# A change to a kernel

A Trainium2 kernel in raw Bass. Each change is traced through the code before it is run; then its result is given, and at the end why.

## The inputs

From the reference program:

~~~python
D_MODEL = 1024
BATCH = 1
SEQ = 256
DEPTH = 1
HEAD_DIM = 64
N_HEADS_TOTAL = D_MODEL // HEAD_DIM
N_HEADS_MOBA = N_HEADS_TOTAL // 2
N_HEADS_SWA = N_HEADS_TOTAL - N_HEADS_MOBA
N_KV_SWA = 2
GQA_GROUP = N_HEADS_SWA // N_KV_SWA
MIX_WIDTH = N_HEADS_TOTAL * HEAD_DIM
MOBA_BLOCK = 256
MOBA_TOPK = 3
MOBA_QCHUNK = 16
SWA_WINDOW = 128
N_BUCKETS = 32
MAX_DISTANCE = 128
D_FF = 4 * D_MODEL
EPS = 1e-6
W_A = N_HEADS_MOBA * HEAD_DIM
W_QB = N_HEADS_SWA * HEAD_DIM
W_KVB = N_KV_SWA * HEAD_DIM
D_IN = 3 * W_A + W_QB + 2 * W_KVB
MIX_WIDTH_2 = 256
CONV_K = 3
GMLP_GROUPS = 4
GMLP_CHUNK = 128
SB_HEADS = MIX_WIDTH_2 // HEAD_DIM
FOX_HEADS = MIX_WIDTH_2 // HEAD_DIM
Q_BLOCK = 128
N_BRANCH = 4
FFN_HIDDEN = -(-8 * D_MODEL // (3 * 256)) * 256
IN_SPLIT_SIZES = (MIX_WIDTH_2, MIX_WIDTH_2, MIX_WIDTH_2, 2 * MIX_WIDTH_2, MIX_WIDTH_2, MIX_WIDTH_2, MIX_WIDTH_2,
                  MIX_WIDTH_2, MIX_WIDTH_2, MIX_WIDTH_2, FOX_HEADS, N_BRANCH * D_MODEL)
def setup_inputs(seed=0):
    out = dict(first_inputs(seed))
    for name, value in second_inputs(seed + 1).items():
        if name != "x":
            out[name + "_2"] = value
    return out
def setup_inputs(seed=0):
    import zlib
    import numpy as np
    out = dict(_drawn_inputs(seed))
    spreads = {}
    factors = {'sinks': 6.327,
     'b1': 5.465,
     'b2': 8.0,
     'gmlp_ln_g_2': 6.344,
     'gmlp_ln_b_2': 26.21,
     'fox_q_norm_g_2': 8.0,
     'fox_k_norm_g_2': 8.0,
     'b_spatial_2': 3.483,
     'norm_ffn_g_2': 3.115}
    for name, (base, spread) in spreads.items():
        noise = np.random.default_rng([zlib.crc32(name.encode()), seed]).standard_normal(out[name].shape)
        drawn = base * np.exp(spread * noise) if base else spread * noise
        out[name] = __import__('jax').numpy.asarray(drawn.astype(out[name].dtype))
    for name, factor in factors.items():
        out[name] = (out[name] * factor).astype(out[name].dtype)
    return out
~~~

## The kernel

This version passes the check below. Parts that the changes do not touch are left out, as marked.

~~~python
import numpy as np
import concourse.bass as bass
from concourse import mybir
from contextlib import ExitStack
P = 128
ROWS = 256
RT = ROWS // P
D = 1024
KT = D // P
HD = 64
SCALE = HD ** -0.5
EPS = 1e-6
# ... lines 13 to 23 left out
D_FF = 4 * D
# ... lines 25 to 28 left out
RING = 4
# ... lines 30 to 40 left out
V_B1, V_NMIX, V_NFFN, V_CONV, V_GQ, V_GK, V_BSP, V_ROWS = 24, 56, 64, 72, 78, 79, 80, 84
C_SH1, C_SC1, C_G1, C_SH2, C_SC2, C_G2 = range(6)
# ... lines 43 to 45 left out
U_UP1 = U_OUT1 + KT
U_DOWN1 = U_UP1 + D_FF // P
# ... lines 48 to 60 left out
def first_stream():
    order = [("ada", i) for i in range(ADA_FIRST)]
    i = ADA_FIRST
    for u in range(U_UP1):
# ... lines 65 to 72 left out
def raw_place(u):
    if u < U_UP1:
        place = PLACE[("w", u)]
        return place % FIRST_RING, place // FIRST_RING + 1
    return u % RING, (u - U_UP1) // RING + 1
# ... lines 78 to 81 left out
F_PROJ1 = 15
F_UP1 = F_PROJ1 + D_FF // P
# ... lines 84 to 88 left out
X_PROJ1, X_UP1, X_PROJ2, X_OUT2, X_UP2 = range(5)
# ... lines 90 to 110 left out
def build_program(nc, a):
# ... lines 112 to 120 left out
    w_ada_rows = a["w_ada"][0]
# ... lines 122 to 132 left out
    with ctx:
        def sb(name, shape, dt=f32, scope=ctx):
            return scope.enter_context(nc.sbuf_tensor(name, shape, dt))
        def sem(name):
            return ctx.enter_context(nc.semaphore(name))
# ... lines 138 to 141 left out
        xT = sb("xT", [P, KT, 2 * ROWS], f32r)
        x = sb("x_rows", [P, RT, D])
        xr = sb("rows_tmp", [P, RT, D])
        tmpT = sb("tmpT", [P, 4, ROWS])
        act_t = sb("act_t", [P, 4, ROWS])
        val_t = sb("val_t", [P, 4, ROWS])
        vrows = sb("vrows", [V_EARLY, P])
        vrows2 = sb("vrows2", [V_ROWS - V_EARLY, P])
        vT = sb("vT", [P, V_ROWS])
        cT = sb("cT", [P, KT])
# ... lines 152 to 154 left out
        G1 = sb("G1", [P, D])
        G2 = sb("G2", [P, D])
        b2row = sb("b2row", [1, D])
# ... lines 158 to 200 left out
        with ExitStack() as s1:
            hid = sb("hid", [P, D_FF // P, 2 * ROWS], f32r, s1)
        with ExitStack() as s2:
# ... lines 204 to 207 left out
            ada_sum = sb("ada_sum", [P, 5 * D], f32, s2)
            raw_more = sb("raw_more", [P, FIRST_RING - RING, UNIT], f32, s2)
        with ExitStack() as s3:
            yT = sb("yT", [P, 8, 2 * ROWS], f32r, s3)
            sig = sb("sig", [P, RT, D], f32, s3)
# ... lines 213 to 225 left out
        merged = xr
        acc = [ctx.enter_context(nc.psum_tensor(f"acc{i}", [P, 512], f32)) for i in range(4)]
        aux = [ctx.enter_context(nc.psum_tensor(f"aux{i}", [P, 512], f32)) for i in range(4)]
        first_full = [sem(f"first_full{i}") for i in range(FIRST_RING)]
        raw_full = [sem(f"raw_full{i}") for i in range(RING)]
        rounded, split_ready, unit_done, rows_ready = sem("rounded"), sem("split_ready"), sem("unit_done"), sem("rows_ready")
        acc_free = sem("acc_free")
        ada_zeroed, ada_zeroed2, ada_bias, ada_bias2 = (sem(n) for n in ("ada_zeroed", "ada_zeroed2", "ada_bias", "ada_bias2"))
        ada_used, gain_scaled, g2_full, g2_used = (sem(n) for n in ("ada_used", "gain_scaled", "g2_full", "g2_used"))
        mod_psum, mod_summed, mod_ready = sem("mod_psum"), sem("mod_summed"), sem("mod_ready")
        shift_summed = sem("shift_summed")
        vec2_loaded, gain_loaded = sem("vec2_loaded"), sem("gain_loaded")
        gain2_loaded, late_loaded = sem("gain2_loaded"), sem("late_loaded")
        x_loaded, vec_loaded, misc_loaded = sem("x_loaded"), sem("vec_loaded"), sem("misc_loaded")
        bias_loaded = [sem("bias_loaded_moba"), sem("bias_loaded_window")]
        consts_made, relw_zeroed, relw_made = sem("consts_made"), sem("relw_zeroed"), sem("relw_made")
        vec_cols, vec_ready, c_ready = sem("vec_cols"), sem("vec_ready"), sem("c_ready")
        dist_done, dist_copied, dist_stored = sem("dist_done"), sem("dist_copied"), sem("dist_stored")
        bank_squared = sem("bank_squared")
        ss_ready, rstd_ready, normed, resid = sem("ss_ready"), sem("rstd_ready"), sem("normed"), sem("resid")
        nt_ready, tmpT_done, xT_ready = sem("nt_ready"), sem("tmpT_done"), sem("xT_ready")
        sums_inverted = sem("sums_inverted")
        scores, scored, exped, p_scaled = sem("scores"), sem("scored"), sem("exped"), sem("p_scaled")
        pt_psum, pt_copied, pv_done, mix_ready = sem("pt_psum"), sem("pt_copied"), sem("pv_done"), sem("mix_ready")
        nsink_made = sem("nsink_made")
# ... lines 251 to 256 stand in the diff
        f_e, f_l, logf_ready = sem("f_e"), sem("f_l"), sem("logf_ready")
        cum_psum, cum_ready, aug_made = sem("cum_psum"), sem("cum_ready"), sem("aug_made")
        z_copied, arg_made = sem("z_copied"), sem("arg_made")
        logf_psum, logf_copied = sem("logf_psum"), sem("logf_copied")
        ws_psum, ws_copied, ws_ready = sem("ws_psum"), sem("ws_copied"), sem("ws_ready")
        ln_stat, ln_rstd_ready, vn_ready, gmix_done, yb_ready, yb_psum = (sem(n) for n in ("ln_stat", "ln_rstd_ready", "vn_ready", "gmix_done", "yb_ready", "yb_psum"))
        y_ready = sem("y_ready")
        xc_ready, conv_ready = sem("xc_ready"), sem("conv_ready")
        fx_stat, fx_rstd_ready, fx_normed, fx_psum, fxT_ready = (sem(n) for n in ("fx_stat", "fx_rstd_ready", "fx_normed", "fx_psum", "fxT_ready"))
        z_psum, z_abs, z_exp, z_ln, sp_made, sp_masked = (sem(n) for n in ("z_psum", "z_abs", "z_exp", "z_ln", "sp_made", "sp_masked"))
        arg_psum, w_exped, w_masked, pvs_done, sb_ready, fox_ready = (sem(n) for n in ("arg_psum", "w_exped", "w_masked", "pvs_done", "sb_ready", "fox_ready"))
        dve_step, pool_step = sem("dve_step"), sem("pool_step")
        out_ready, out_done = sem("out_ready"), sem("out_done")
        block = ctx.enter_context(nc.Block())
        def slot_of(u):
            return u % RING
        def raw_slot(r):
            return raw[:, r, :] if r < RING else raw_more[:, r - RING, :]
        def col_src(w, col):
            return w[:, :, col:col + P]
        def proj1_col(k):
            if k < 8:
                return k * P
# ... lines 280 to 288 left out
        def _(sp):
# ... lines 290 to 301 left out
            for place, (kind, k) in enumerate(STREAM):
                slot_free(place)
                slot, done = raw_slot(place % FIRST_RING), first_full[place % FIRST_RING]
                if kind == "ada":
                    chunk, kt = divmod(k, KT)
                    sp.dma_start(slot, w_ada[:, kt, D * chunk:D * (chunk + 1)]).then_inc(done, 16)
# ... lines 308 to 313 left out
                if place == 0:
                    sp.wait_ge(ada_zeroed, 2)
                    sp.dma_start(ada_sum[0:1, 0:2 * D], a["b_ada"][:, 0:2 * D]).then_inc(ada_bias, 16)
# ... lines 317 to 319 left out
                if kind == "w" and k in BIAS_AFTER:
# ... lines 321 to 323 left out
                    for g in range(P // COPIES):
                        sp.dma_start(dbias[COPIES * g:COPIES * (g + 1), heads, :],
                                     bass.AP(tensor=bias_dram.tensor, offset=P - 1 - COPIES * g + N_MOBA * half * COPIES * DIST,
# ... lines 327 to 330 left out
                if (kind, k) == ("w", U_UP1 - 1):
# ... lines 332 to 340 left out
                    sp.wait_ge(g2_used, 1)
                    sp.dma_start(G2[0:1, :], a["b_ada"][:, D * C_G2:]).then_inc(g2_full, 16)
            sp.wait_ge(ada_used, ADA_UNITS)
            with sp.Fori(0, D_FF // P // RING) as i:
                for k in range(RING):
                    free(U_UP1 + RING * i + k)
                    sp.dma_start(slot8(U_UP1 + k), w1[:, :, bass.ds(RING * P * i + P * k, P)]).then_inc(full(U_UP1 + k), 16)
            sp.dma_start(xr[:, 1, :], norm_gains[3].partition_broadcast(P)).then_inc(gain2_loaded, 16)
            with sp.Fori(0, D_FF // P // RING) as i:
                for k in range(RING):
                    free(U_DOWN1 + RING * i + k)
                    sp.dma_start(raw[:, slot_of(U_DOWN1 + k), :], w2[bass.ds(RING * P * i + P * k, P), :])\
# ... lines 353 to 359 left out
            for n in range(N_BRANCH):
                u0 = U_GB + n * (KT + 2)
                for k in range(KT + 2):
                    free(u0 + k)
                    if k < KT:
                        src = w_in2_rows[P * k:P * (k + 1), C_GATE + D * n:C_GATE + D * (n + 1)]
# ... lines 366 to 371 left out
            with sp.Fori(0, FF2 // P // 2) as i:
                for k in range(RING):
                    free(U_UP2 + RING * i + k)
                    sp.dma_start(slot8(U_UP2 + k), w_up2[:, :, bass.ds(2 * P * i + FF2 * (k % 2) + P * (k // 2), P)])\
# ... lines 376 to 385 left out
        def _(pool):
# ... lines 387 to 391 left out
            def rsqrt(out, tmp, in_, scale, n, done):
                link(nc.gpsimd.tensor_scalar(tmp, in_, scale, EPS, ALU.mult, ALU.add))
                nc.gpsimd.tensor_tensor(out, tmp, mhalf[:, 0:n], ALU.pow).then_inc(done, 1)
            nc.gpsimd.memset(ada_sum[:, D * C_SC1:D * (C_SC1 + 1)], 0.0).then_inc(ada_zeroed, 1)
# ... lines 396 to 417 left out
            nc.gpsimd.memset(G2[:, :], 0.0).then_inc(g2_used, 1)
            for chunk in range(2, 5):
                nc.gpsimd.memset(ada_sum[:, D * chunk:D * (chunk + 1)], 0.0).then_inc(ada_zeroed2, 1)
            def norm_rstd(n, r):
                if n in (N_Y1, N_Y2):
                    pool.wait_ge(bank_squared, 4 * (N_Y1, N_Y2).index(n) + 2 * r + 2)
                    link(nc.gpsimd.tensor_tensor(ss[:, n, r, 0:1], ss[:, n, r, 0:1], ss[:, n, r, 1:2], ALU.add))
                else:
                    pool.wait_ge(ss_ready, SQUARE_ORDER.index((n, r)) + 1)
                rsqrt(rstd[:, n, r:r + 1], ms[:, n, r:r + 1], ss[:, n, r, 0:1], 1.0 / D, 1, rstd_ready)
# ... lines 428 to 431 left out
            sums = ada_sum[:, D * C_G1:D * (C_G1 + 1)]
            nc.gpsimd.tensor_tensor(sums, sums, G1[:, :], ALU.mult).then_inc(gain_scaled, 1)
# ... lines 434 to 436 left out
            pool.wait_ge(g2_used, KT + 1)
            pool.wait_ge(gain2_loaded, 16)
            nc.gpsimd.tensor_tensor(G2[:, :], G2[:, :], xr[:, 1, :], ALU.mult).then_inc(gain_scaled, 1)
# ... lines 440 to 469 left out
        def _(act):
            A = nc.scalar.activation
            def round_unit(full, raw_unit, wait_full, wait_free, s):
# ... lines 473 to 475 left out
                A(wh[:, s, :], raw_unit, ACT.Copy).then_inc(rounded, 1)
            def round_static(u):
                if u < U_END:
                    r, count = raw_place(u)
                    full = (first_full if u < U_UP1 else raw_full)[r]
# ... lines 481 to 484 left out
            junk = [t[:, :, :].rearrange("p a b -> p (a b)") for t in (act_t, val_t)]
            def square_rows(n, r):
                A(junk[r if n == N_IN1 else 1], x[:, r, :], ACT.Square, accum_out=ss[:, n, r, 0:1]).then_inc(ss_ready, 1)
            def square_banks(n, r, rows, u_last):
                for c in range(2):
# ... lines 490 to 494 left out
                    A(junk[0][:, 512 * c:512 * (c + 1)], acc[g][:, :], ACT.Square, accum_out=ss[:, n, r, c:c + 1])\
                        .then_inc(bank_squared, 1)
            def from_transposed(t, r, kts, scale, bias=None):
                for kt in kts:
# ... lines 499 to 505 left out
                    kw = {} if bias is None else {"bias": bias[:, kt:kt + 1]}
                    A(tmpT[:, kt % 4, P * r:P * (r + 1)], src, ACT.Identity, scale=scale[:, kt:kt + 1], **kw).then_inc(tmpT_done, 1)
            def from_transposed_plain(t, r):
                for half in range(2):
                    act.wait_ge(nt_ready, 4 * t + 2 * r + half + 1)
                    act.wait_ge(xT_ready, X_COUNT * t + (KT * r + 4 if half else 0))
                    A(tmpT[:, :, P * r:P * (r + 1)], aux[2 * r + half][:, :].rearrange("p (t n) -> p t n", t=4), ACT.Copy)\
                        .then_inc(tmpT_done, 4)
            def from_transposed_both(t, scale, bias, units):
                for kt in range(KT):
# ... lines 516 to 519 left out
                    A(tmpT[:, kt % 4, :], aux[kt // 2][:, ROWS * (kt % 2):ROWS * (kt % 2) + ROWS], ACT.Identity,
                      scale=scale[:, kt:kt + 1], bias=bias[:, kt:kt + 1]).then_inc(tmpT_done, 2)
# ... lines 522 to 528 left out
            A(cT[:, :], vT[:, V_C:V_C + KT], ACT.Silu).then_inc(c_ready, 1)
            act.wait_ge(ada_zeroed2, 3)
            act.dma_start(ada_sum[0:1, 2 * D:], a["b_ada"][:, 2 * D:5 * D]).then_inc(ada_bias2, 16)
# ... lines 532 to 538 left out
            late = [(V_B1, 32, a["b1"][0].rearrange("(t p) -> t p", p=P)),
# ... lines 540 to 552 left out
            A(dist_rows[:, :], aux[1][0:N_HEADS, 0:DIST], ACT.Copy).then_inc(dist_copied, 1)
            act.wait_ge(dist_copied, 1)
            act.dma_start(bias_dram, dist_rows[:, :].unsqueeze(1).to_broadcast([N_HEADS, COPIES, DIST])).then_inc(dist_stored, 16)
            for r in range(RT):
                act.wait_ge(rstd_ready, r + 1)
                A(xr[:, r, :], x[:, r, :], ACT.Copy, scale=rstd[:, N_IN1, r:r + 1]).then_inc(normed, 1)
            act.wait_ge(vec_cols, 2)
            A(vT[:, V_EARLY:], aux[2][:, 0:V_ROWS - V_EARLY], ACT.Copy).then_inc(vec_ready, 1)
            for kt in range(KT):
                act.wait_ge(mod_psum, kt // 4 + 1)
                A(junk[0][:, P * kt:P * (kt + 1)], acc[kt // 4][:, P * (kt % 4):P * (kt % 4 + 1)], ACT.Identity,
# ... lines 564 to 568 left out
            def leave_bank(k):
                act.wait_ge(unit_done, k + 1)
                bank = acc[k % 4]
                if k < 4:
                    A(qT[:, k, :], bank[:, 0:ROWS], ACT.Copy, scale=SCALE).then_inc(acc_free, 1)
                elif k < 8:
                    A(kT[:, k - 4, :], bank[:, 0:ROWS], ACT.Copy).then_inc(acc_free, 1)
                elif k == 11:
                    A(vall[:, 0, 0:W_A], acc[0][:, :], ACT.Copy)
                    A(vall[:, 1, 0:W_A], acc[1][:, :], ACT.Copy).then_inc(acc_free, 1)
                elif 12 <= k < 16:
                    A(qT[:, k - 8, :], bank[:, 0:ROWS], ACT.Copy, scale=SCALE).then_inc(acc_free, 1)
                elif k == 16:
                    for kv in range(N_KV):
                        for half in range(2):
                            ins = A(kT[HD * half:HD * (half + 1), 4 + kv, :], bank[HD * kv:HD * (kv + 1), 0:ROWS], ACT.Copy)
                    ins.then_inc(acc_free, 1)
                elif k == 17:
                    A(vall[:, :, W_A:], bank[:, 0:ROWS].rearrange("p (r n) -> p r n", r=RT), ACT.Copy).then_inc(acc_free, 1)
            def exp_head(h):
                for r in range(RT):
# ... lines 590 to 596 left out
                    A(probs[:, b, lo:lo + n], logits[:, b, lo:lo + n], ACT.Exp, bias=nmax[:, h, r:r + 1], scale=-1.0,
                      accum_out=lsum[:, h, r:r + 1]).then_inc(exped, 1)
            def scale_head(h):
                b = h % 2
                act.wait_ge(sums_inverted, h + 1)
                A(probs[:, b, 0:128], probs[:, b, 0:128], ACT.Copy, scale=rsum[:, h, 0:1])
                A(probs[:, b, 129:385], probs[:, b, 129:385], ACT.Copy, scale=rsum[:, h, 1:2]).then_inc(p_scaled, 1)
            def copy_probsT(h):
# ... lines 605 to 609 left out
                A(probsT[:, b, :], src[:, 0:384], ACT.Copy).then_inc(pt_copied, 1)
# ... lines 611 to 622 left out
                for k in PROJ_SLOTS.get(i, []):
                    leave_bank(k)
                if 1 <= i <= N_HEADS:
                    copy_probsT(i - 1)
            def gain_rows(g):
                for half in range(2):
                    act.wait_ge(g_psum, 2 * g + half + 1)
                    A((G1, G2)[g][:, 512 * half:512 * (half + 1)], aux[half][:, :], ACT.Copy).then_inc(g_ready, 1)
            round_static(U_UP1 + 1)
            gain_rows(0)
            square_banks(N_Y1, 0, ROWS_OUT1, U_UP1 - 1)
            act.wait_ge(resid, 1)
            square_rows(N_FF1, 0)
            square_banks(N_Y1, 1, ROWS_OUT1, U_UP1 - 1)
            sh2 = modT[:, M_SH2:M_SH2 + KT]
            from_transposed(X_UP1, 0, range(4), A2, sh2)
            act.wait_ge(resid, 2)
            square_rows(N_FF1, 1)
            round_static(U_UP1 + 2)
            from_transposed(X_UP1, 0, range(4, KT), A2, sh2)
            from_transposed(X_UP1, 1, range(KT), A2, sh2)
            with act.Fori(0, D_FF // P // RING) as i:
                for k in range(RING):
# ... lines 646 to 660 stand in the diff
            A(wspT[:, :, :], aux[2][:, :].rearrange("p (g t) -> p g t", g=4), ACT.Copy).then_inc(ws_copied, 1)
            act.wait_ge(late_loaded, 16 * 6)
            A(wfh[:, :, :], wf[:, :, :], ACT.Copy).then_inc(wf_split, 1)
            square_banks(N_Y2, 0, ROWS_DOWN1, U_PROJ2 - 1)
            round_static(U_PROJ2)
            act.wait_ge(resid, 3)
            square_rows(N_MIX, 0)
            round_static(U_PROJ2 + 1)
            square_banks(N_Y2, 1, ROWS_DOWN1, U_PROJ2 - 1)
            round_static(U_PROJ2 + 2)
            nmix = vT[:, V_NMIX:V_NMIX + KT]
            from_transposed(X_PROJ2, 0, range(KT), nmix)
            act.wait_ge(resid, 4)
            square_rows(N_MIX, 1)
            round_static(U_PROJ2 + 3)
            from_transposed(X_PROJ2, 1, range(KT), nmix)
            for k in range(22):
                if k >= 1:
                    round_static(U_PROJ2 + k + AHEAD)
                act.wait_ge(unit_done, U_PROJ2 + k + 1)
                if k == 3:
                    for r in range(RT):
                        A(gu[:, r, :], acc[r][:, :], ACT.Gelu_apprx_tanh).then_inc(acc_free, 1)
                elif 4 <= k < 6:
                    A(sbT[:, k - 4, :], acc[k - 2][:, 0:ROWS], ACT.Copy, scale=SCALE).then_inc(acc_free, 1)
                elif 6 <= k < 8:
                    A(sbT[:, k - 4, :], acc[k - 6][:, 0:ROWS], ACT.Copy).then_inc(acc_free, 1)
                elif k == 11:
                    for r in range(RT):
                        A(svq[:, r, :], acc[2 + r][:, :], ACT.Copy).then_inc(acc_free, 1)
                elif k == 15:
                    for r in range(RT):
                        A(fkv[:, r, :], acc[r][:, :], ACT.Copy).then_inc(acc_free, 1)
                elif 16 <= k < 20:
                    A(cbc[:, k - 16, :], acc[(2, 3, 0, 1)[k - 16]][:, 0:ROWS], ACT.Copy).then_inc(acc_free, 1)
            def softplus_parts(h):
# ... lines 697 to 704 left out
                A(buf, buf, ACT.Ln, bias=1.0).then_inc(z_ln, 1)
            for n in range(N_BRANCH):
                for k in range(KT + 2):
# ... lines 708 to 710 left out
                    if k == KT - 1:
                        for g in range(4):
# ... lines 713 to 720 left out
                            A(sig[:, g // 2, 512 * (g % 2):512 * (g % 2) + 512], acc[g][:, :], ACT.Sigmoid).then_inc(sig_done, 1)
                        round_static(U_GB + i + AHEAD)
                    for step, h in steps_at(ACT_STEPS, i):
                        if step == "LOGF":
                            act.wait_ge(f_psum, 1)
                            A(fraw[:, :], aux[1][0:4, 0:ROWS], ACT.Identity, bias=bf[:, :]).then_inc(f_added, 1)
# ... lines 727 to 731 left out
                            A(ft[:, :], ft[:, :], ACT.Ln, bias=1.0).then_inc(f_l, 1)
                        elif step == "CUM":
# ... lines 734 to 736 left out
                            A(cumq[0:4, 0:4:2, :], sums, ACT.Copy)
                            A(cumk[32:36, 0:4:2, :], sums, ACT.Copy, scale=-1.0)
                            A(cumq[64:68, 1:4:2, :], sums, ACT.Copy)
                            A(cumk[96:100, 1:4:2, :], sums, ACT.Copy, scale=-1.0).then_inc(cum_ready, 1)
                        elif step == "LOGT":
                            act.wait_ge(logf_psum, 1)
                            A(logf[:, :, :], aux[1][:, ROWS:ROWS + 8].rearrange("p (r h) -> p r h", r=RT), ACT.Copy)\
                                .then_inc(logf_copied, 1)
                        elif step == "FTQ" or step == "FTK":
                            s = int(step == "FTK")
                            act.wait_ge(fx_psum, s + 1)
                            gain = (gqs[:, 0:1], vT[:, V_GK:V_GK + 1])[s]
                            A(fT[:, 2 * s:2 * s + 2, :], aux[3 - s][:, :].rearrange("p (t n) -> p t n", t=2), ACT.Identity,
# ... lines 750 to 770 left out
            nffn = vT[:, V_NFFN:V_NFFN + KT]
# ... lines 772 to 776 left out
            with act.Fori(0, FF2 // P // 2) as i:
                for k in range(RING):
# ... lines 779 to 781 left out
                    A(act_t[:, k, :], acc[k][:, ROWS:], ACT.Copy).then_inc(part_copied, 1)
                    if k % 2 == 1:
                        act.wait_ge(acc_free, F_PROJ2 + RING * i + k)
                        A(act_t[:, k - 1, :], val_t[:, k - 1, :], ACT.Silu).then_inc(silu_done, 1)
# ... lines 786 to 788 left out
        def _(dve):
# ... lines 790 to 804 left out
            def normalise(n, r):
                dve.wait_ge(rstd_ready, RSTD_ORDER.index((n, r)) + 1)
                V.tensor_scalar(xr[:, r, :], x[:, r, :], rstd[:, n, r:r + 1], None, ALU.mult).then_inc(normed, 1)
            def split_columns(t, r, kts, n):
                for kt in kts[::n]:
                    dve.wait_ge(tmpT_done, X_COUNT * t + KT * r + kt + n)
                    src = tmpT[:, kt % 4:kt % 4 + n, P * r:P * (r + 1)]
                    hi, lo = (xT[:, kt:kt + n, o + P * r:o + P * (r + 1)] for o in (0, ROWS))
                    link(V.tensor_copy(hi, src))
                    V.tensor_tensor(lo, src, hi.bitcast(f32), ALU.subtract).then_inc(xT_ready, n)
            def split_both(t, units):
                for kt in range(0, KT, 2):
                    dve.wait_ge(tmpT_done, X_COUNT * t + 2 * kt + 4)
                    src, dst = tmpT[:, kt % 4:kt % 4 + 2, :], xT[:, kt:kt + 2, :]
# ... lines 819 to 822 left out
            def gated(n, r, c, gain):
                dve.wait_ge(bank_squared, 4 * (N_Y1, N_Y2).index(n) + 2 * r + c + 1)
                cols = slice(512 * c, 512 * (c + 1))
                ins = V.tensor_tensor(xr[:, r, cols], acc[2 * r + c][:, :], gain[:, cols], ALU.mult)
                if c == 1:
                    link(ins)
            def gated_residual(n, r):
                dve.wait_ge(rstd_ready, RSTD_ORDER.index((n, r)) + 1)
                V.scalar_tensor_tensor(out=x[:, r, :], in0=xr[:, r, :], scalar=rstd[:, n, r:r + 1], in1=x[:, r, :],
                                       op0=ALU.mult, op1=ALU.add).then_inc(resid, 1)
            def plain_residual(r, rows, u_last, half_done=None):
                for c in range(2):
# ... lines 835 to 840 left out
                    ins = V.tensor_tensor(xs, acc[g][:, :], xs, ALU.add)
# ... lines 842 to 845 left out
            V.memset(ada_sum[:, D * C_SH1:D * (C_SH1 + 1)], 0.0).then_inc(ada_zeroed, 1)
            V.memset(val_t[:, :, :], 0.0).then_inc(hid_ready, RING)
            dve.wait_ge(vec_cols, 1)
            V.tensor_copy(vT[:, 0:V_EARLY], aux[0][:, 0:V_EARLY]).then_inc(vec_ready, 1)
            dve.wait_ge(c_ready, 1)
            dve.wait_ge(ada_bias, 16)
            def ada(i):
# ... lines 853 to 857 left out
                sums = ada_sum[:, D * chunk:D * (chunk + 1)]
                V.scalar_tensor_tensor(out=sums, in0=raw_slot(place % FIRST_RING), scalar=cT[:, kt:kt + 1], in1=sums,
                                       op0=ALU.mult, op1=ALU.add).then_inc(ada_used, 1)
# ... lines 861 to 867 left out
            sum_columns(modT[:, M_SC1:M_SC1 + KT], acc[2:4], 2)
            dve.wait_ge(mod_summed, 2)
            V.scalar_tensor_tensor(out=A1[:, :], in0=modT[:, M_SC1:M_SC1 + KT], scalar=1.0, in1=vT[:, V_N0:V_N0 + KT],
                                   op0=ALU.add, op1=ALU.mult).then_inc(mod_ready, 1)
# ... lines 872 to 874 left out
            V.tensor_scalar(nsink[:, :], sinks[:, :], -1.0, None, ALU.mult).then_inc(nsink_made, 1)
# ... lines 876 to 880 left out
            def score_head(h, bias):
# ... lines 882 to 889 left out
                V.tensor_tensor_reduce(out=logits[:, b, 0:128], in0=bank[:, 0:128], in1=bias[:, 128:256], scale=-1.0,
                                       scalar=first, op0=ALU.add, op1=ALU.min, accum_out=nmax[:, h, 0:1]).then_inc(scored, 1)
                V.tensor_tensor_reduce(out=logits[:, b, 129:385], in0=bank[:, 128:384], in1=bias[:, 0:256], scale=-1.0,
                                       scalar=first, op0=ALU.add, op1=ALU.min, accum_out=nmax[:, h, 1:2]).then_inc(scored, 1)
            def scale_head(h):
                dve.wait_ge(exped, 2 * h + 2)
                link(V.reciprocal(rsum[:, h, :], lsum[:, h, :]))
                V.tensor_scalar(probs[:, 1, 0:128], probs[:, 1, 0:128], rsum[:, h, 0:1], None, ALU.mult)
                V.tensor_scalar(probs[:, 1, 129:385], probs[:, 1, 129:385], rsum[:, h, 1:2], None, ALU.mult).then_inc(p_scaled, 1)
# ... lines 899 to 901 left out
            for i in range(N_HEADS + 2):
# ... lines 903 to 917 left out
                if i >= 3 and i % 2 == 1:
                    p = (i - 3) // 2
                    dve.wait_ge(pv_done, 2 * p + 2)
                    if p == 0:
                        dve.wait_ge(unit_done, U_OUT1)
                    split(xT[:, p, :], aux[3][:, 0:ROWS], mix_ready)
            dve.wait_ge(g_ready, 2)
            gated(N_Y1, 0, 0, G1)
            gated(N_Y1, 0, 1, G1)
            sum_columns(modT[:, M_SH2:M_SH2 + KT], aux[2:4], 4, [0])
            gated_residual(N_Y1, 0)
            sum_columns(modT[:, M_SH2:M_SH2 + KT], aux[2:4], 4, [1])
            sum_columns(modT[:, M_SC2:M_SC2 + KT], aux[0:2], 6)
            dve.wait_ge(mod_summed, 6)
            V.scalar_tensor_tensor(out=A2[:, :], in0=modT[:, M_SC2:M_SC2 + KT], scalar=1.0, in1=vT[:, V_N2:V_N2 + KT],
                                   op0=ALU.add, op1=ALU.mult).then_inc(mod_ready, 1)
            normalise(N_FF1, 0)
            gated(N_Y1, 1, 0, G1)
            gated(N_Y1, 1, 1, G1)
            gated_residual(N_Y1, 1)
            split_columns(X_UP1, 0, range(4), 4)
            low_static(U_UP1 + 1)
            normalise(N_FF1, 1)
            split_columns(X_UP1, 0, range(4, KT), 4)
            split_columns(X_UP1, 1, range(KT), 2)
            low_static(U_UP1 + 2)
# ... lines 944 to 962 stand in the diff
            dve.wait_ge(g_ready, 4)
            low_static(U_PROJ2 - 1)
            gated(N_Y2, 0, 0, G2)
            gated(N_Y2, 0, 1, G2)
            gated_residual(N_Y2, 0)
            low_static(U_PROJ2)
            normalise(N_MIX, 0)
            low_static(U_PROJ2 + 1)
            gated(N_Y2, 1, 0, G2)
            gated(N_Y2, 1, 1, G2)
            split_columns(X_PROJ2, 0, range(4), 2)
            gated_residual(N_Y2, 1)
            split_columns(X_PROJ2, 0, range(4, KT), 2)
            low_static(U_PROJ2 + 2)
            low_static(U_PROJ2 + 3)
            normalise(N_MIX, 1)
            split_columns(X_PROJ2, 1, range(KT), 2)
            V.memset(xcp[:, :, 0:2], 0.0)
            for k in range(22):
                if k >= 1:
                    low_static(U_PROJ2 + k + AHEAD)
                if k == 5:
                    for r in range(RT):
                        dve.wait_ge(acc_free, F_UP1 + r + 1)
                        link(V.bn_stats(bnst[:, r, :], gu[:, r, MIX:]))
                        V.bn_aggr(bnag[:, r, :], bnst[:, r, :]).then_inc(ln_stat, 1)
                if k == 7:
                    for r in range(RT):
                        dve.wait_ge(ln_rstd_ready, r + 1)
                        link(V.tensor_scalar(vn[:, r, :], gu[:, r, MIX:], bnag[:, r, 0:1], ln_rstd[:, r:r + 1],
                                             ALU.subtract, ALU.mult))
                        link(V.tensor_tensor(vn[:, r, :], vn[:, r, :], lng[:, :], ALU.mult))
                        V.tensor_tensor(vn[:, r, :], vn[:, r, :], lnb[:, :], ALU.add).then_inc(vn_ready, 1)
                if k == 17:
                    for r in range(RT):
                        dve.wait_ge(acc_free, F_UP1 + 8 + r + 1)
                        for s, src in enumerate((svq[:, r, 256:512], fkv[:, r, 0:256])):
                            link(V.tensor_tensor(fsq[:, 256 * s:256 * (s + 1)], src, src, ALU.mult))
# ... lines 1001 to 1003 left out
                if k == 19:
                    for r in range(RT):
                        dve.wait_ge(fx_rstd_ready, r + 1)
                        for s, src in enumerate((svq[:, r, 256:512], fkv[:, r, 0:256])):
                            v = src.rearrange("p (h d) -> p h d", h=4)
                            V.tensor_tensor(v, v, fx_rstd[:, r, 4 * s:4 * s + 4].unsqueeze(2).to_broadcast([P, 4, HD]),
                                            ALU.mult).then_inc(fx_normed, 1)
                if k == 20 or k == 21:
                    t = k - 20
                    dve.wait_ge(unit_done, U_PROJ2 + k + 1)
                    V.tensor_tensor(xcp[:, t, 2:], acc[2 + t][:, 0:ROWS], cbc[:, 2 + t, :], ALU.mult).then_inc(xc_ready, 1)
            dve.wait_ge(xc_ready, 2)
            for t in range(2):
                wc = [vT[:, V_CONV + 2 * j + t:V_CONV + 2 * j + t + 1] for j in range(3)]
                o = val_t[:, t, :]
                link(V.tensor_scalar(o, xcp[:, t, 2:], wc[2], None, ALU.mult))
                link(V.scalar_tensor_tensor(out=o, in0=xcp[:, t, 1:ROWS + 1], scalar=wc[1], in1=o, op0=ALU.mult, op1=ALU.add))
                link(V.scalar_tensor_tensor(out=o, in0=xcp[:, t, 0:ROWS], scalar=wc[0], in1=o, op0=ALU.mult, op1=ALU.add))
                link(V.tensor_tensor(o, o, cbc[:, t, :], ALU.mult))
                split(yT[:, t, :], o, conv_ready)
            def merge(n, r):
                dve.wait_ge(gated_out, 4 * n + 2 * r + 2)
                V.tensor_tensor(merged[:, r, :], merged[:, r, :], sig[:, r, :], ALU.add).then_inc(merged_ready, 2)
            for n in range(N_BRANCH):
                for k in range(KT + 2):
# ... lines 1029 to 1031 left out
                    else:
                        for r in range(RT):
                            for g in (2 * r, 2 * r + 1):
# ... lines 1035 to 1040 left out
                                V.tensor_tensor(dst, acc[g][:, :], sig[:, r, half], ALU.mult).then_inc(gated_out, 1)
# ... lines 1042 to 1048 left out
                    for step, h in steps_at(DVE_STEPS, i):
                        if step == "GMIX":
                            dve.wait_ge(gmix_done, 1)
                            for g in range(4):
                                cols = slice(HD * g, HD * (g + 1))
                                ins = V.scalar_tensor_tensor(out=yb[:, :, cols],
                                                             in0=aux[3][:, P * g:P * (g + 1)].rearrange("p (r e) -> p r e", r=RT),
                                                             scalar=vT[:, V_BSP + g:V_BSP + g + 1], in1=gu[:, :, cols],
                                                             op0=ALU.add, op1=ALU.mult)
# ... lines 1058 to 1066 left out
                        elif step == "Z":
                            dve.wait_ge(z_ln, h + 1)
                            V.scalar_tensor_tensor(out=probs[:, 0, 0:384], in0=aux[0][:, 0:384], scalar=0.0,
                                                   in1=logits[:, 0, 0:384], op0=ALU.max, op1=ALU.add).then_inc(sp_made, 1)
# ... lines 1071 to 1073 left out
                        elif step == "ARG":
                            dve.wait_ge(arg_psum, h + 1)
                            dve.wait_ge(z_copied, h + 1)
                            V.tensor_tensor(logits[:, 0, 0:384], aux[1][:, 0:384], z_sb[:, :], ALU.add).then_inc(arg_made, 1)
# ... lines 1078 to 1106 left out
            with dve.Fori(0, FF2 // P // 2) as i:
                for k in range(RING):
                    low_unit(U_UP2 + AHEAD + k + 1 + RING * i, slot_of(U_UP2 + AHEAD + k), slot_of(U_UP2 + AHEAD + k))
                    dve.wait_ge(part_copied, RING * i + k + 1)
                    V.tensor_tensor(val_t[:, k, :], acc[k][:, 0:ROWS], act_t[:, k, :], ALU.add).then_inc(acc_free, 1)
                    if k % 2 == 1:
                        t = 2 * i + k // 2
                        dve.wait_ge(acc_free, F_PROJ2 + RING * i + k + 1)
                        dve.wait_ge(silu_done, t + 1)
                        V.tensor_tensor(val_t[:, k, :], val_t[:, k, :], act_t[:, k - 1, :], ALU.mult).then_inc(gate_up_done, 1)
                        dve.wait_ge(gate_up_done, t + 1)
                        V.tensor_copy(hid[:, t, 0:ROWS], val_t[:, k, :]).then_inc(hid_sq, 1)
                        dve.wait_ge(hid_sq, D_FF // P + t + 1)
                        V.tensor_tensor(hid[:, t, ROWS:], val_t[:, k, :], hid[:, t, 0:ROWS].bitcast(f32),
# ... lines 1121 to 1126 left out
        def _(pe):
# ... lines 1128 to 1130 left out
            def col_unit(u, wait, bank, moving, waits=None):
                s = slot_of(u)
                pe.wait_ge(split_ready, wait)
                for kt in range(KT):
                    if waits is not None:
                        pe.wait_ge(xT_ready, waits(kt))
                    w = slice(P * kt, P * (kt + 1))
                    hi, lo = moving[:, kt, 0:ROWS], moving[:, kt, ROWS:]
                    mm(bank[:, 0:ROWS], wh[:, s, w], hi, start=(kt == 0), stop=False)
                    mm(bank[:, 0:ROWS], wh[:, s, w], lo, start=False, stop=False)
                    ins = mm(bank[:, 0:ROWS], wl[:, s, w], hi, start=False, stop=(kt == KT - 1))
                ins.then_inc(unit_done, 1)
            def both_unit(u, wait, bank, moving, waits=None):
                s = slot_of(u)
                pe.wait_ge(split_ready, wait)
                for kt in range(KT):
                    if waits is not None:
                        pe.wait_ge(xT_ready, waits(kt))
                    w = slice(P * kt, P * (kt + 1))
                    mm(bank[:, :], wh[:, s, w], moving[:, kt, :], start=(kt == 0), stop=False, skip_group_check=True)
                    ins = mm(bank[:, 0:ROWS], wl[:, s, w], moving[:, kt, 0:ROWS], start=False, stop=(kt == KT - 1),
                             skip_group_check=True)
                ins.then_inc(unit_done, 1)
# ... lines 1154 to 1168 left out
            def wide_half(u, still, r, first, last, bank_wait=None):
                s = slot_of(u)
                pe.wait_ge(split_ready, u + 1)
                for g in (2 * r, 2 * r + 1):
                    if bank_wait is not None:
                        pe.wait_ge(bank_wait[0], bank_wait[1] + g + 1)
                    ins = three(acc[g][:, :], still, r, s, slice(512 * (g % 2), 512 * (g % 2) + 512), first, last)
# ... lines 1176 to 1200 left out
            def columns_ready(t):
                return lambda kt: X_COUNT * t + KT + 2 * (kt // 2) + 2
            def transpose_sums(chunk, banks):
                for t in range(KT):
                    lo = D * chunk + P * t
# ... lines 1206 to 1220 left out
            to_columns_both(xr, X_PROJ1, normed)
            pe.wait_ge(consts_made, 4)
            pe.wait_ge(ada_used, KT)
            transpose_sums(C_SH1, acc[0:2])
            pe.wait_ge(ada_used, 2 * KT)
            transpose_sums(C_SC1, acc[2:4])
            pe.wait_ge(mod_ready, 1)
            def proj1_unit(k):
                if 8 <= k < 12:
                    if k == 8:
                        pe.wait_ge(acc_free, 6)
                    narrow_unit(k, k - 8, acc, xT)
                elif k < 17:
                    if k >= 4:
                        pe.wait_ge(acc_free, k - 3 if k < 8 else (9, 9, 9, 9, 10)[k - 12])
                    col_unit(k, k + 1, acc[k % 4], xT, (lambda kt: X_COUNT * X_PROJ1 + 4 * (kt // 2) + 4) if k == 0 else None)
                else:
                    pe.wait_ge(acc_free, 11)
                    pe.wait_ge(split_ready, k + 1)
                    for r in range(RT):
                        for kt in range(KT):
                            ins = three(acc[k % 4][:, P * r:P * (r + 1)], xT[:, kt, :], r, slot_of(k), slice(P * kt, P * (kt + 1)),
# ... lines 1243 to 1300 left out
            def out1_half(t, r):
                if t == 0 and r == 0:
                    pe.wait_ge(acc_free, F_PROJ1)
                pe.wait_ge(mix_ready, t + 1)
                ins = wide_half(U_OUT1 + t, xT[:, t, :], r, t == 0, t == KT - 1)
                if r == 1:
                    ins.then_inc(unit_done, 1)
            pe.wait_ge(acc_free, 8)
            pe.wait_ge(xT_ready, X_COUNT * (X_PROJ1 + 1))
            for i in range(N_HEADS + 2):
                if i < N_HEADS:
                    if i == N_MOBA:
                        pe.wait_ge(acc_free, F_PROJ1)
                    score(i)
                for k in PROJ_SLOTS.get(i, []):
                    proj1_unit(k)
                if i >= OUT_SLOT:
                    out1_half((i - OUT_SLOT) // 2, (i - OUT_SLOT) % 2)
                if 1 <= i <= N_HEADS:
                    transpose_probs(i - 1)
                if i >= 3 and i % 2 == 1:
                    weigh_pair(i - 3)
            pe.wait_ge(gain_scaled, 1)
            pe.wait_ge(scored, 2 * N_HEADS)
            sums_to_rows(ada_sum[:, D * C_G1:D * (C_G1 + 1)])
            out1_half(KT - 1, 0)
            pe.wait_ge(ada_used, ADA_UNITS)
            pe.wait_ge(pt_copied, N_HEADS)
            transpose_sums(C_SH2, aux[2:4])
            out1_half(KT - 2, 1)
            pe.wait_ge(g_ready, 2)
            transpose_sums(C_SC2, aux[0:2])
            out1_half(KT - 1, 1)
            pe.wait_ge(mod_ready, 2)
            for r in range(RT):
                to_columns(xr, r, X_UP1, normed, RT + r + 1)
            pe.wait_ge(resid, RT)
# ... lines 1338 to 1344 stand in the diff
                wide_unit(U_DOWN1 + k, hid[:, k, :], k == 0, False, (acc_free, F_UP1 - RING) if k == 0 else None)
                if k == n_hid // 2:
                    pe.wait_ge(late_loaded, 16 * 6)
                if n_hid // 2 <= k < n_hid // 2 + 4:
                    g = k - n_hid // 2
                    mm(acc[g][:, :], ones[0:1, 0:P], b2row[0:1, 512 * (g % 2):512 * (g % 2) + 512], start=False, stop=False)
            pe.wait_ge(gain_scaled, 2)
            sums_to_rows(G2)
            for g in range(4):
                ins = transpose(aux[2][:, P * g:P * (g + 1)], wsp[:, g, :])
            ins.then_inc(ws_psum, 1)
            pe.wait_ge(hid_ready, RING + n_hid)
            for r in range(RT):
                wide_rows(U_DOWN1, lambda k: hid[:, k, :], range(n_hid - RING, n_hid), r, None, n_hid - 1)
            pe.wait_ge(g_ready, 4)
            pe.wait_ge(ws_copied, 1)
            to_columns(xr, 0, X_PROJ2, normed, 2 * RT + 1)
            pe.wait_ge(resid, RT + 1)
            for r in range(RT):
                for k in range(4):
                    pe.wait_ge(xT_ready, X_COUNT * X_PROJ2 + KT * r + 2 * k + 2)
                    ins = narrow_half(U_PROJ2 + k, k, acc[r], xT, r)
                    if r == 0 and k == 2:
                        to_columns(xr, 1, X_PROJ2, normed, 2 * RT + 2)
# ... lines 1369 to 1371 left out
            for k in range(4, 22):
                u = U_PROJ2 + k
                if k < 8:
                    if k >= 6:
                        pe.wait_ge(acc_free, F_UP1 + k - 5)
                    col_unit(u, u + 1, acc[(2, 3, 0, 1)[k - 4]], xT)
                elif k < 12:
                    if k == 8:
                        pe.wait_ge(acc_free, F_UP1 + 4)
                    narrow_unit(u, k - 8, acc[2:], xT)
                elif k < 16:
                    if k == 12:
                        pe.wait_ge(acc_free, F_UP1 + 6)
                    narrow_unit(u, k - 12, acc, xT)
                else:
                    pe.wait_ge(acc_free, F_UP1 + (7, 8, 9, 10, 11, 12)[k - 16])
                    col_unit(u, u + 1, acc[(2, 3, 0, 1, 2, 3)[k - 16]], xT)
                if k == 17:
# ... lines 1390 to 1392 left out
                    for kt in range(KT):
                        hi, lo = xT[:, kt, 0:ROWS], xT[:, kt, ROWS:]
# ... lines 1395 to 1398 left out
            for n in range(N_BRANCH):
                for k in range(KT + 2):
                    i = n * (KT + 2) + k
                    u = U_GB + i
                    if k < KT:
                        if k == 0 and n == 0:
                            pe.wait_ge(acc_free, F_PROJ2)
                            wide_half(u, xT[:, k, :], 0, True, False)
                            pe.wait_ge(xc_ready, 2)
                            wide_half(u, xT[:, k, :], 1, True, False).then_inc(unit_done, 1)
                        else:
                            wide_unit(u, xT[:, k, :], k == 0, k == KT - 1, (gated_out, 4 * (n - 1)) if k == 0 else None)
# ... lines 1411 to 1487 left out
            for r in range(RT):
                for k in range(RING):
                    if k % 4 == 0:
                        pe.wait_ge(xT_ready, X_COUNT * X_OUT2 + KT * r + 4)
                    ins = wide_half(U_OUT2 + k, xT[:, k, :], r, k == 0, False)
# ... lines 1493 to 1497 left out
            wide_rows(U_OUT2, lambda k: xT[:, k, :], range(RING, KT), 0, None, KT - 1)
            wide_rows(U_OUT2, lambda k: xT[:, k, :], range(RING, KT - 1), 1, None, KT - 1)
            to_columns(xr, 0, X_UP2, normed, 3 * RT + 1)
            wide_rows(U_OUT2, lambda k: xT[:, k, :], range(KT - 1, KT), 1, None, KT - 1)
            to_columns(xr, 1, X_UP2, normed, 3 * RT + 2)
            pe.wait_ge(resid, 3 * RT)
            with pe.Fori(0, FF2 // P // 2) as i:
                for k in range(RING):
                    pe.wait_ge(acc_free, F_PROJ2 - RING + k + 1 + RING * i)
                    both_unit(U_UP2 + k, U_UP2 + k + 1 + RING * i, acc[k], xT, columns_ready(X_UP2) if k == 0 else None)
            n_hid = FF2 // P
            for k in range(n_hid - RING):
                pe.wait_ge(hid_ready, RING + D_FF // P + k + 1)
                wide_unit(U_DOWN2 + k, hid[:, k, :], k == 0, False, (acc_free, F_PROJ2 + 2 * n_hid - 4) if k == 0 else None)
            pe.wait_ge(hid_ready, RING + D_FF // P + n_hid)
            for r in range(RT):
                wide_rows(U_DOWN2, lambda k: hid[:, k, :], range(n_hid - RING, n_hid), r, None, n_hid - 1)
# ... lines 1515 to 1530 left out
def kernel(**inputs):
# ... lines 1532 to 1542 left out
    aps["out"] = nc.dram_tensor("out_rows", (1, ROWS, D), mybir.dt.float32, kind="ExternalOutput").ap()
# ... lines 1544 to 1546 left out
~~~

## The check

Each version is built for the chip and then run in the instruction-level simulator with its race detector on. The run must end, and the outputs must be finite and agree with the reference within bounds. A version can fail by a data race, a semaphore race, a deadlock, NaN or inf, wrong values, a read of memory that it has not written, or a refusal by the build. The simulator fills memory that was never written with NaN and refuses most reads of bytes that still belong to an earlier tile.

## Change 1, to the kernel above

~~~diff
--- before.py
+++ after.py
@@ -251,6 +251,7 @@
         g_psum, g_ready = sem("g_psum"), sem("g_ready")
         hid_hi, hid_sq, hid_ready, silu_done = sem("hid_hi"), sem("hid_sq"), sem("hid_ready"), sem("silu_done")
         part_copied, gate_up_done = sem("part_copied"), sem("gate_up_done")
+        up1_copied, up1_squared = sem("up1_copied"), sem("up1_squared")
         sig_done, merged_ready = sem("sig_done"), sem("merged_ready")
         gated_out = sem("gated_out")
         wf_split, f_psum, f_added, f_abs = (sem(n) for n in ("wf_split", "f_psum", "f_added", "f_abs"))
@@ -646,15 +647,16 @@
                     round_looped(U_UP1 + AHEAD, i, k)
                     act.wait_ge(unit_done, U_UP1 + k + 1 + RING * i)
                     act.wait_ge(hid_ready, RING * i + k + 1)
-                    A(act_t[:, k, :], acc[k][:, 0:ROWS], ACT.Relu, bias=vT[:, bass.ds(V_B1 + k + RING * i, 1)]).then_inc(acc_free, 1)
-                    act.wait_ge(acc_free, F_PROJ1 + k + 1 + RING * i)
-                    A(hid[:, RING * i + k, 0:ROWS], act_t[:, k, :], ACT.Square).then_inc(hid_hi, 1)
-                    if k == 1:
-                        act.wait_ge(g2_used, i + 1)
-                        act.dma_start(xr[:, 0, :], w_ada_rows[bass.ds(P * i, P), D * C_G2:]).then_inc(g2_full, 16)
+                    A(act_t[:, k, :], acc[k][:, ROWS:], ACT.Identity, bias=vT[:, bass.ds(V_B1 + k + RING * i, 1)]).then_inc(up1_copied, 1)
+                    act.wait_ge(up1_squared, RING * i + k + 1)
+                    A(hid[:, RING * i + k, 0:ROWS], val_t[:, k, :], ACT.Copy).then_inc(hid_hi, 1)
+            act.dma_start(xr[:, 0, :], w_ada_rows[0:P, D * C_G2:]).then_inc(g2_full, 16)
             with act.Fori(0, D_FF // P // RING - 1) as i:
                 for k in range(RING):
                     round_looped(U_DOWN1 + AHEAD, i, k)
+                    if k == RING - 1:
+                        act.wait_ge(g2_used, i + 2)
+                        act.dma_start(xr[:, 0, :], w_ada_rows[bass.ds(P * i + P, P), D * C_G2:]).then_inc(g2_full, 16)
             round_static(U_PROJ2 - 1)
             gain_rows(1)
             act.wait_ge(ws_psum, 1)
@@ -944,19 +946,26 @@
             with dve.Fori(0, D_FF // P // RING) as i:
                 for k in range(RING):
                     low_unit(U_UP1 + AHEAD + k + 1 + RING * i, slot_of(U_UP1 + AHEAD + k), slot_of(U_UP1 + AHEAD + k))
+                    dve.wait_ge(up1_copied, RING * i + k + 1)
+                    V.tensor_tensor(act_t[:, k, :], acc[k][:, 0:ROWS], act_t[:, k, :], ALU.add).then_inc(acc_free, 1)
                     dve.wait_ge(acc_free, F_PROJ1 + k + 1 + RING * i)
-                    V.tensor_tensor(val_t[:, k, :], act_t[:, k, :], act_t[:, k, :], ALU.mult).then_inc(hid_sq, 1)
-                    dve.wait_ge(hid_sq, RING * i + k + 1)
+                    V.scalar_tensor_tensor(out=val_t[:, k, :], in0=act_t[:, k, :], scalar=0.0, in1=act_t[:, k, :],
+                                           op0=ALU.max, op1=ALU.mult).then_inc(up1_squared, 1)
+                    dve.wait_ge(up1_squared, RING * i + k + 1)
                     dve.wait_ge(hid_hi, RING * i + k + 1)
                     V.tensor_tensor(hid[:, RING * i + k, ROWS:], val_t[:, k, :], hid[:, RING * i + k, 0:ROWS].bitcast(f32),
                                     ALU.subtract).then_inc(hid_ready, 1)
-                dve.wait_ge(g2_full, 16 * i + 32)
-                dve.wait_ge(g2_used, i + 1)
-                V.scalar_tensor_tensor(out=G2[:, :], in0=xr[:, 0, :], scalar=cT[:, bass.ds(i, 1)], in1=G2[:, :],
-                                       op0=ALU.mult, op1=ALU.add).then_inc(g2_used, 1)
+            dve.wait_ge(g2_full, 32)
+            dve.wait_ge(g2_used, 1)
+            V.scalar_tensor_tensor(out=G2[:, :], in0=xr[:, 0, :], scalar=cT[:, 0:1], in1=G2[:, :],
+                                   op0=ALU.mult, op1=ALU.add).then_inc(g2_used, 1)
             with dve.Fori(0, D_FF // P // RING - 1) as i:
                 for k in range(RING):
                     low_unit(U_DOWN1 + AHEAD + k + 1 + RING * i, slot_of(U_DOWN1 + AHEAD + k), slot_of(U_DOWN1 + AHEAD + k))
+                dve.wait_ge(g2_full, 16 * i + 48)
+                dve.wait_ge(g2_used, i + 2)
+                V.scalar_tensor_tensor(out=G2[:, :], in0=xr[:, 0, :], scalar=cT[:, bass.ds(i + 1, 1)], in1=G2[:, :],
+                                       op0=ALU.mult, op1=ALU.add).then_inc(g2_used, 1)
             dve.wait_ge(wf_split, 1)
             V.tensor_tensor(wfl[:, :, :], wf[:, :, :], wfh[:, :, :].bitcast(f32), ALU.subtract).then_inc(wf_split, 1)
             V.tensor_scalar(gqs[:, :], vT[:, V_GQ:V_GQ + 1], SCALE, None, ALU.mult)
@@ -1338,7 +1347,7 @@
             with pe.Fori(0, D_FF // P // RING) as i:
                 for k in range(RING):
                     pe.wait_ge(acc_free, F_PROJ1 - RING + k + 1 + RING * i)
-                    col_unit(U_UP1 + k, U_UP1 + k + 1 + RING * i, acc[k], xT, columns_ready(X_UP1) if k == 0 else None)
+                    both_unit(U_UP1 + k, U_UP1 + k + 1 + RING * i, acc[k], xT, columns_ready(X_UP1) if k == 0 else None)
             n_hid = D_FF // P
             for k in range(n_hid - RING):
                 pe.wait_ge(hid_ready, RING + k + 1)
~~~

### Trace

1. The hunks in order:
   - Two semaphores are added, `up1_copied` and `up1_squared`.
   - ACT up loop: `Relu` from `acc[k][:, 0:ROWS]` becomes `Identity` from `acc[k][:, ROWS:]` into `act_t`. `Square` becomes `Copy` from `val_t` into `hid`. The `xr[:, 0, :]` loads move, one to after the loop and seven into the down loop.
   - DVE up loop: an add of `acc[k][:, 0:ROWS]` now raises `acc_free`, and a max/mult into `val_t` raises `up1_squared`. The increment and the wait on `hid_sq` are gone. The G2 accumulations move in step with the loads.
   - PE up loop: `col_unit` becomes `both_unit`, which uses all 512 columns of `acc[k]`.

2. PE hunk. `both_unit` writes `wh` times `moving[:, kt, :]` over 512 fp32 columns, 2048 bytes, exactly one bank. `start` is on kt=0 only. `wl` times hi adds to columns 0..255, whose bits the first matmul set. The Trainium skill (PSUM page) says that `first_mm` clears the bank's bits and later matmuls accumulate where they are set. Hi products plus `wl` terms sit in the low half and lo products in the high half, so low plus high plus b1 is the old sum. For k=0, `columns_ready(X_UP1)` covers hi and lo of both row tiles, as those columns are read. Values hold.

3. Do ACT and DVE collide on a bank? ACT waits `unit_done`, reads the high half and raises `up1_copied`. DVE waits `up1_copied >= RING*i+k+1`, then reads the low half and raises `acc_free`. PE returns to bank 0 at i=1 after `acc_free >= 15-4+1+4 = 16`, the first DVE increment. At i=7, k=3 it waits 43, which is the increment for the 28th unit (15+28), the previous use of bank 3. The total reaches 47 = F_UP1. Each bank is handed on in a chain, with no gap.

4. Changing the incrementer of `acc_free`: ACT supplies the first 15, and DVE's first follows `up1_copied`, issued by ACT later than those. ACT's next increments, in the PROJ2 part, follow its wait for `up1_squared >= 32`, which comes after all 32 DVE increments. The order is total.

5. Reuse of `act_t` and `val_t`. ACT waits `hid_ready >= RING*i+k+1`. With 4 from the initial memset, at i=1, k=0 the value 5 means unit 0 has finished its subtract. At i=0 it is met at once. The earlier junk squares into those buffers are ACT's own, and in the up loop DVE touches `val_t` only after `up1_copied`. DVE's in-place add into `act_t` is followed by a wait on `acc_free >= 16` at the first trip, reached only when the add is complete. `max(v,0)*v` is the squared relu. ACT copies `val_t` after `up1_squared`, and the subtract waits for both `up1_squared` and `hid_hi`. `act_t` is SBUF, and each DVE instruction has at most one PSUM tensor input. This part is sound.

6. G2 loads: the first, rows 0..127, has no wait on `g2_used`. Could it overwrite a live `xr[:, 0, :]`? ACT has waited for `unit_done` of the 32 up units, which PE issues after its transposes of xr, and they complete in order. DVE's reads precede the splits that PE waited for. The load does not touch G2.

7. G2 counts. `g2_full`: the SP bias row gives 16 and the first ACT load 16, so DVE's 32 needs both complete. DVE then raises `g2_used` from 1 to 2. ACT at i=0 of the down loop waits 2, loads rows 128..255, and DVE waits 48. The middle trip i=3 waits 5 on ACT and 96 on DVE. The last, i=6, waits 8, loads rows 896..1023, and DVE waits 144 with `cT` column 7. `g2_used` ends at 9 = KT+1, which Pool expects.

8. Can the moved waits form a cycle? ACT rounds its k=3 unit before waiting `g2_used`. DVE's four `low_unit` calls of trip i need only rounds already done, and its previous accumulation supplies the count ACT needs. PE's units up to `n_hid - RING` precede its `gain_scaled` wait. No cycle shows; the bodies of `round_looped` and `low_unit` are left out.

9. The removed increment. The old up loop had `.then_inc(hid_sq, 1)` once per unit, 8 x 4 = 32 times. Who else relies on that total? In the FF2 loop DVE has `V.tensor_copy(hid[:, t, 0:ROWS], val_t[:, k, :]).then_inc(hid_sq, 1)` and then `dve.wait_ge(hid_sq, D_FF // P + t + 1)`. D_FF // P = 32. At i=0, k=1, t=0 the wait asks for 33.

10. Count at that wait after the change: the up loop contributes 0, since its instructions raise `acc_free`, `up1_squared` and `hid_ready`. The copy for t=0 contributes 1. So `hid_sq` stands at 1 against 33. The diff does not edit this line. No other printed line raises `hid_sq`, and before the change the sum was exactly 32 + 1 = 33. Later copies cannot help, because DVE itself sits at the wait.

11. Consequence: DVE never reaches the `hid` subtract, so the second MLP's `hid_ready` stays short. ACT runs out of `acc_free`, since DVE raises it; PE stalls for banks and for `hid_ready >= RING + 32 + k + 1`. No other engine can release DVE. The neighbouring counts there (`part_copied`, `silu_done`, `gate_up_done`) do not draw on the removed increments.

12. The first MLP and the G2 path trace clean. The stale base of 32 on `hid_sq` is certain on every schedule, and nothing found earlier preempts it. The forecast is a hang in the second MLP's up loop, at DVE's wait for 33 on `hid_sq`.

Verdict before the run: it deadlocks (chance of passing: 3 in 100).

### Result

The version deadlocked.

~~~text
DeadlockException: Deadlock detected!
simulate(): machine quiescent with 38 timeline(s) still parked — deadlock:
  core 0 I-1806: parked on SemWait { wait: SyncWait { sync_type: semaphore, id: 114, ant_name: Some("acc_free"), wait_mode: sem_ge_reg, wait_value: None, wait_reg: Some("Activation_tmp_1803") }, receive_overhead_ns: 8 }
  core 0 I-5876: parked on SemWait { wait: SyncWait { sync_type: semaphore, id: 111, ant_name: Some("split_ready"), wait_mode: sem_ge_reg, wait_value: None, wait_reg: Some("PE_tmp_5873") }, receive_overhead_ns: 29 }
~~~

## Trying a fix

Steps 9 to 11 found it: `hid_sq` is 1 when DVE wants 33. DVE stops at i=0, k=1, so ACT's register wait on `acc_free` fits k=3, `F_PROJ2 + 3`, and PE's `split_ready` wait likely awaits DVE's `low_unit`.

~~~diff
--- before.py
+++ after.py
@@ -1126,5 +1126,5 @@
                         dve.wait_ge(gate_up_done, t + 1)
                         V.tensor_copy(hid[:, t, 0:ROWS], val_t[:, k, :]).then_inc(hid_sq, 1)
-                        dve.wait_ge(hid_sq, D_FF // P + t + 1)
+                        dve.wait_ge(hid_sq, t + 1)
                         V.tensor_tensor(hid[:, t, ROWS:], val_t[:, k, :], hid[:, t, 0:ROWS].bitcast(f32),
                                         ALU.subtract).then_inc(hid_ready, 1)
~~~

With the base of 32 gone, the copy for t raises `hid_sq` to t + 1, exactly what the wait asks, so the subtract still follows its own copy. No other printed line waits on `hid_sq`; a wait in a left-out line would be the risk. `acc_free` still gains 32 in the first up loop and `g2_used` still ends at KT + 1. A race or wrong value hidden behind the hang remains possible, but the chains traced for the first MLP hold. Chance of passing: 90 in 100.

The patched version passed the check.

The run confirms that the stale base of 32 was the only obstacle to the check; the patched version was not run on a chip. The patch cures the fault: each subtract still waits for its own copy. It adds no order and gives up no part of the change. Raising `hid_sq` once per unit in the first up loop, as before the change, would also restore the count. No other printed line waits on `hid_sq`, and a left-out wait that still counted on the old base would have hung this run too. The reading of PE's `split_ready` wait rests on left-out lines.

## Why change 1 failed

The deciding rule is the arithmetic in the code: a wait for at least a count is met only if the increments that remain can reach it. Before the change the first up loop's 8 x 4 = 32 squares supplied the base. The Trainium skill's page on debugging hangs lists unsatisfiable semaphore waits as a usual cause, so a chip would hang too.

The trace in hindsight. The forecast was right, by the right cause; steps 9 and 10 decided it.

Step 11 is false in "PE stalls for banks and for `hid_ready`". DVE has raised `acc_free` twice in the FF2 loop, so PE's bank waits there up to `F_PROJ2 + 2` are met, and the message shows PE on `split_ready`. PE never gets to the later `hid_ready` wait.

Step 8 found no cycle with the bodies of `round_looped` and `low_unit` left out. The run bears that out: the patched version keeps the G2 schedule and the split banks, and it passes.

To carry over. When a change removes increments of a semaphore, or moves them to another one, look for every remaining wait on the old semaphore whose count includes them, on any engine, and recount it.
